# Attention score matmuls grouped into PSUM banks by operand start partition, and a two-value issue interval for attention chunks

A Trainium2 kernel in Tile, reviewed for correctness before it was run.

## The reference

~~~python
import jax
import jax.numpy as jnp
from jax import lax
import numpy as np
D_MODEL = 1024
BATCH = 1
SEQ = 256
DEPTH = 2
HEAD_DIM = 64
MLA_HEADS = 6
MLA_NOPE = 64
MLA_ROPE = 32
MLA_V = 64
MLA_Q_RANK = 256
MLA_KV_RANK = 128
ROPE_THETA = 10000.0
MLA_Q_BLOCK = 128
MOBA_HEADS = 6
MOBA_BLOCK = 256
MOBA_TOPK = 3
MOBA_Q_CHUNK = 32
DIL_PATTERNS = ((128, 1), (512, 4), (2048, 16))
DIL_GROUP_HEADS = 4
DIL_HEADS = DIL_GROUP_HEADS * len(DIL_PATTERNS)
N_ALIBI = DIL_HEADS + MOBA_HEADS
N_BRANCHES = 3
D_FF = 2816
NORM_EPS = 1e-6
NEG_INF = -1e30
MLA_IN = MLA_Q_RANK + MLA_KV_RANK + MLA_ROPE
MOBA_IN = 3 * MOBA_HEADS * HEAD_DIM
DIL_IN = 3 * DIL_HEADS * HEAD_DIM
GATE_IN = N_BRANCHES * D_MODEL
IN_COLS = MLA_IN + MOBA_IN + DIL_IN + GATE_IN
MLA_OUT = MLA_HEADS * MLA_V
MOBA_OUT = MOBA_HEADS * HEAD_DIM
DIL_OUT = DIL_GROUP_HEADS * HEAD_DIM
kernel_name = 'hybrid_mla_moba_dilated_block'
def rms_norm(x, gain):
    xf = x.astype(jnp.float32)
    y = xf * lax.rsqrt(jnp.mean(xf * xf, axis=-1, keepdims=True) + NORM_EPS)
    return (y * gain.astype(jnp.float32)).astype(x.dtype)
def swiglu(h, w_gate, w_up, w_down):
    a = jnp.einsum('bsd,df->bsf', h, w_gate)
    u = jnp.einsum('bsd,df->bsf', h, w_up)
    return jnp.einsum('bsf,fd->bsd', jax.nn.silu(a) * u, w_down)
def alibi_slopes():
    return 2.0 ** (-8.0 * jnp.arange(1, N_ALIBI + 1, dtype=jnp.float32) / N_ALIBI)
def rope_tables(seq):
    pos = jnp.arange(seq, dtype=jnp.float32)
    inv = ROPE_THETA ** (-jnp.arange(0, MLA_ROPE, 2, dtype=jnp.float32) / MLA_ROPE)
    ang = pos[:, None] * inv[None, :]
    return jnp.cos(ang), jnp.sin(ang)
def apply_rope(t, cos, sin):
    cos = cos.astype(t.dtype)
    sin = sin.astype(t.dtype)
    t1, t2 = jnp.split(t, 2, axis=-1)
    return jnp.concatenate([t1 * cos - t2 * sin, t1 * sin + t2 * cos], axis=-1)
def mla_attention(h_cq, h_ckv, h_krope, q_norm, w_uq, kv_norm, w_ukv):
    B, S, _ = h_cq.shape
    cos, sin = rope_tables(S)
    c_q = rms_norm(h_cq, q_norm)
    q = jnp.einsum('bsr,rk->bsk', c_q, w_uq).reshape(B, S, MLA_HEADS, MLA_NOPE + MLA_ROPE)
    q = jnp.concatenate([q[..., :MLA_NOPE], apply_rope(q[..., MLA_NOPE:], cos[:, None], sin[:, None])], axis=-1)
    c_kv = rms_norm(h_ckv, kv_norm)
    kv = jnp.einsum('bsr,rk->bsk', c_kv, w_ukv).reshape(B, S, MLA_HEADS, MLA_NOPE + MLA_V)
    k_rope = apply_rope(h_krope, cos, sin)
    k = jnp.concatenate([kv[..., :MLA_NOPE], jnp.broadcast_to(k_rope[:, :, None, :], (B, S, MLA_HEADS, MLA_ROPE))], axis=-1)
    v = kv[..., MLA_NOPE:]
    q, k, v = (t.transpose(0, 2, 1, 3) for t in (q, k, v))
    scale = (MLA_NOPE + MLA_ROPE) ** -0.5
    nb = S // MLA_Q_BLOCK
    q_blocks = q.reshape(B, MLA_HEADS, nb, MLA_Q_BLOCK, MLA_NOPE + MLA_ROPE).transpose(2, 0, 1, 3, 4)
    kpos = jnp.arange(S)
    def block(args):
        qi, i = args
        s = jnp.einsum('bhqd,bhkd->bhqk', qi, k).astype(jnp.float32) * scale
        qpos = i * MLA_Q_BLOCK + jnp.arange(MLA_Q_BLOCK)
        s = jnp.where(kpos[None, :] <= qpos[:, None], s, NEG_INF)
        p = jax.nn.softmax(s, axis=-1).astype(v.dtype)
        return jnp.einsum('bhqk,bhkd->bhqd', p, v)
    o = lax.map(block, (q_blocks, jnp.arange(nb)))
    return o.transpose(1, 0, 3, 2, 4).reshape(B, S, MLA_OUT)
def moba_attention(q, k, v, slopes):
    B, H, S, D = q.shape
    nb = -(-S // MOBA_BLOCK)
    sp = nb * MOBA_BLOCK
    pad = ((0, 0), (0, 0), (0, sp - S), (0, 0))
    qp, kp, vp = (jnp.pad(t, pad) for t in (q, k, v))
    kb = kp.reshape(B, H, nb, MOBA_BLOCK, D)
    vb = vp.reshape(B, H, nb, MOBA_BLOCK, D)
    k_mean = jnp.mean(kb, axis=3)
    k_sel_n = min(MOBA_TOPK, nb)
    scale = D ** -0.5
    bi = jnp.arange(B)[:, None, None, None]
    hi = jnp.arange(H)[None, :, None, None]
    blk_ids = jnp.arange(nb)
    offs = jnp.arange(MOBA_BLOCK)
    slope5 = slopes[None, :, None, None, None]
    def chunk(c):
        start = c * MOBA_Q_CHUNK
        qc = lax.dynamic_slice_in_dim(qp, start, MOBA_Q_CHUNK, axis=2)
        b_own = start // MOBA_BLOCK
        tpos = start + jnp.arange(MOBA_Q_CHUNK)
        gate = jnp.einsum('bhqd,bhnd->bhqn', qc, k_mean).astype(jnp.float32)
        gate = jnp.where(blk_ids < b_own, gate, NEG_INF)
        _, idx = lax.top_k(gate, k_sel_n)
        sel_ok = idx < b_own
        k_sel = kb[bi, hi, idx]
        v_sel = vb[bi, hi, idx]
        s_sel = jnp.einsum('bhqd,bhqnpd->bhqnp', qc, k_sel).astype(jnp.float32) * scale
        kpos_sel = idx[..., None] * MOBA_BLOCK + offs
        dist_sel = (tpos[None, None, :, None, None] - kpos_sel).astype(jnp.float32)
        s_sel = jnp.where(sel_ok[..., None], s_sel - slope5 * dist_sel, NEG_INF)
        k_own = lax.dynamic_index_in_dim(kb, b_own, axis=2, keepdims=False)
        v_own = lax.dynamic_index_in_dim(vb, b_own, axis=2, keepdims=False)
        kpos_own = b_own * MOBA_BLOCK + offs
        dist_own = (tpos[:, None] - kpos_own[None, :]).astype(jnp.float32)
        s_own = jnp.einsum('bhqd,bhpd->bhqp', qc, k_own).astype(jnp.float32) * scale
        s_own = jnp.where(dist_own >= 0, s_own - slopes[None, :, None, None] * dist_own, NEG_INF)
        n_sel = k_sel_n * MOBA_BLOCK
        s = jnp.concatenate([s_sel.reshape(B, H, MOBA_Q_CHUNK, n_sel), s_own], axis=-1)
        p = jax.nn.softmax(s, axis=-1).astype(v.dtype)
        p_sel = p[..., :n_sel].reshape(B, H, MOBA_Q_CHUNK, k_sel_n, MOBA_BLOCK)
        p_own = p[..., n_sel:]
        return (jnp.einsum('bhqnp,bhqnpd->bhqd', p_sel, v_sel)
                + jnp.einsum('bhqp,bhpd->bhqd', p_own, v_own))
    o = lax.map(chunk, jnp.arange(sp // MOBA_Q_CHUNK))
    return o.transpose(1, 0, 3, 2, 4).reshape(B, sp, H * D)[:, :S]
def dilated_group_attention(q, k, v, window, dilation, slopes):
    B, H, S, D = q.shape
    L = window // dilation
    span = dilation * L
    P = -(-S // span) * span
    M = P // dilation
    nbk = M // L
    def to_blocks(t):
        t = jnp.pad(t, ((0, 0), (0, 0), (0, P - S), (0, 0)))
        return t.reshape(B, H, M, dilation, D).transpose(0, 1, 3, 2, 4).reshape(B, H, dilation, nbk, L, D)
    def window_keys(t):
        prev = jnp.pad(t[:, :, :, :-1], ((0, 0), (0, 0), (0, 0), (1, 0), (0, 0), (0, 0)))
        return jnp.concatenate([prev, t], axis=4)
    qb = to_blocks(q)
    kw = window_keys(to_blocks(k))
    vw = window_keys(to_blocks(v))
    s = jnp.einsum('bhrnqd,bhrnkd->bhrnqk', qb, kw).astype(jnp.float32) * (D ** -0.5)
    steps = L + jnp.arange(L)[:, None] - jnp.arange(2 * L)[None, :]
    band = (steps >= 0) & (steps <= L)
    before_start = (jnp.arange(nbk)[:, None, None] == 0) & (jnp.arange(2 * L) < L)[None, None, :]
    valid = band[None] & ~before_start
    dist = (steps * dilation).astype(jnp.float32)
    s = jnp.where(valid, s - slopes[None, :, None, None, None, None] * dist, NEG_INF)
    m = jnp.max(s, axis=-1, keepdims=True)
    e = jnp.exp(s - m)
    den = jnp.sum(e, axis=-1)
    o = jnp.einsum('bhrnqk,bhrnkd->bhrnqd', (e / den[..., None]).astype(v.dtype), vw)
    lse = m[..., 0] + jnp.log(den)
    o = o.reshape(B, H, dilation, M, D).transpose(0, 1, 3, 2, 4).reshape(B, H, P, D)[:, :, :S]
    lse = lse.reshape(B, H, dilation, M).transpose(0, 1, 3, 2).reshape(B, H, P)[:, :, :S]
    return o, lse
def hybrid_mixer(h, w_in, q_norm, w_uq, kv_norm, w_ukv, w_br_mla, w_br_moba, w_br_dil, w_out):
    B, S, _ = h.shape
    proj = jnp.einsum('bsd,dk->bsk', h, w_in)
    i0 = MLA_Q_RANK
    i1 = i0 + MLA_KV_RANK
    i2 = i1 + MLA_ROPE
    i3 = i2 + MOBA_IN
    i4 = i3 + DIL_IN
    h_cq, h_ckv, h_kr, h_moba, h_dil, h_gate = jnp.split(proj, [i0, i1, i2, i3, i4], axis=-1)
    slopes = alibi_slopes()
    a = mla_attention(h_cq, h_ckv, h_kr, q_norm, w_uq, kv_norm, w_ukv)
    mqkv = h_moba.reshape(B, S, 3, MOBA_HEADS, HEAD_DIM).transpose(2, 0, 3, 1, 4)
    b = moba_attention(mqkv[0], mqkv[1], mqkv[2], slopes[DIL_HEADS:])
    dqkv = h_dil.reshape(B, S, 3, DIL_HEADS, HEAD_DIM).transpose(2, 0, 3, 1, 4)
    outs, lses = [], []
    for g, (window, dilation) in enumerate(DIL_PATTERNS):
        hs = slice(g * DIL_GROUP_HEADS, (g + 1) * DIL_GROUP_HEADS)
        o_g, l_g = dilated_group_attention(dqkv[0][:, hs], dqkv[1][:, hs], dqkv[2][:, hs], window, dilation, slopes[hs])
        outs.append(o_g)
        lses.append(l_g)
    alpha = jax.nn.softmax(jnp.stack(lses), axis=0)
    c = jnp.einsum('gbhs,gbhsd->bhsd', alpha.astype(outs[0].dtype), jnp.stack(outs))
    c = c.transpose(0, 2, 1, 3).reshape(B, S, DIL_OUT)
    gates = jax.nn.sigmoid(h_gate).reshape(B, S, N_BRANCHES, D_MODEL)
    merged = (gates[:, :, 0] * jnp.einsum('bsk,kd->bsd', a, w_br_mla)
              + gates[:, :, 1] * jnp.einsum('bsk,kd->bsd', b, w_br_moba)
              + gates[:, :, 2] * jnp.einsum('bsk,kd->bsd', c, w_br_dil))
    return jnp.einsum('bsd,de->bse', merged, w_out)
def setup_inputs(seed: int = 0) -> dict:
    key = jax.random.key(seed)
    ks = jax.random.split(key, 20)
    def nrm(k, shape, fan_in):
        return jax.random.normal(k, shape, jnp.float32) * (fan_in ** -0.5)
    def gain(k, shape):
        return 1.0 + 0.01 * jax.random.normal(k, shape, jnp.float32)
    return {
        'x': jax.random.normal(ks[0], (BATCH, SEQ, D_MODEL), jnp.float32),
        'ffn1_norm': gain(ks[1], (DEPTH, D_MODEL)),
        'ffn1_w_gate': nrm(ks[2], (DEPTH, D_MODEL, D_FF), D_MODEL),
        'ffn1_w_up': nrm(ks[3], (DEPTH, D_MODEL, D_FF), D_MODEL),
        'ffn1_w_down': nrm(ks[4], (DEPTH, D_FF, D_MODEL), D_FF),
        'mix_norm': gain(ks[5], (DEPTH, D_MODEL)),
        'w_in': nrm(ks[6], (DEPTH, D_MODEL, IN_COLS), D_MODEL),
        'q_norm': gain(ks[7], (DEPTH, MLA_Q_RANK)),
        'w_uq': nrm(ks[8], (DEPTH, MLA_Q_RANK, MLA_HEADS * (MLA_NOPE + MLA_ROPE)), MLA_Q_RANK),
        'kv_norm': gain(ks[9], (DEPTH, MLA_KV_RANK)),
        'w_ukv': nrm(ks[10], (DEPTH, MLA_KV_RANK, MLA_HEADS * (MLA_NOPE + MLA_V)), MLA_KV_RANK),
        'w_br_mla': nrm(ks[11], (DEPTH, MLA_OUT, D_MODEL), MLA_OUT),
        'w_br_moba': nrm(ks[12], (DEPTH, MOBA_OUT, D_MODEL), MOBA_OUT),
        'w_br_dil': nrm(ks[13], (DEPTH, DIL_OUT, D_MODEL), DIL_OUT),
        'w_out': nrm(ks[14], (DEPTH, D_MODEL, D_MODEL), D_MODEL),
        'ffn2_norm': gain(ks[15], (DEPTH, D_MODEL)),
        'ffn2_w_gate': nrm(ks[16], (DEPTH, D_MODEL, D_FF), D_MODEL),
        'ffn2_w_up': nrm(ks[17], (DEPTH, D_MODEL, D_FF), D_MODEL),
        'ffn2_w_down': nrm(ks[18], (DEPTH, D_FF, D_MODEL), D_FF),
        'final_norm': gain(ks[19], (D_MODEL,)),
    }
def reference(x, ffn1_norm, ffn1_w_gate, ffn1_w_up, ffn1_w_down, mix_norm, w_in, q_norm, w_uq,
              kv_norm, w_ukv, w_br_mla, w_br_moba, w_br_dil, w_out, ffn2_norm, ffn2_w_gate,
              ffn2_w_up, ffn2_w_down, final_norm):
    for l in range(DEPTH):
        x = x + 0.5 * swiglu(rms_norm(x, ffn1_norm[l]), ffn1_w_gate[l], ffn1_w_up[l], ffn1_w_down[l])
        x = x + hybrid_mixer(rms_norm(x, mix_norm[l]), w_in[l], q_norm[l], w_uq[l], kv_norm[l], w_ukv[l],
                             w_br_mla[l], w_br_moba[l], w_br_dil[l], w_out[l])
        x = x + 0.5 * swiglu(rms_norm(x, ffn2_norm[l]), ffn2_w_gate[l], ffn2_w_up[l], ffn2_w_down[l])
    return rms_norm(x, final_norm)
_drawn_inputs = setup_inputs
def setup_inputs(seed=0):
    import zlib
    import numpy as np
    out = dict(_drawn_inputs(seed))
    spreads = {}
    factors = {'ffn1_norm': 8.0,
     'mix_norm': 8.0,
     'q_norm': 8.0,
     'kv_norm': 8.0,
     'ffn2_norm': 8.0,
     'final_norm': 5.682}
    for name, (base, spread) in spreads.items():
        noise = np.random.default_rng([zlib.crc32(name.encode()), seed]).standard_normal(out[name].shape)
        drawn = base * np.exp(spread * noise) if base else spread * noise
        out[name] = jnp.asarray(drawn.astype(out[name].dtype))
    for name, factor in factors.items():
        out[name] = (out[name] * factor).astype(out[name].dtype)
    return out
~~~

## The kernel before

This version failed with a data race:

~~~text
PsumBankConflict: PSUM bank conflict (core 0): PE WRITE(mx_0_sbmoba000_3057) and the earlier PE WRITE(mx_0_sbmoba000_3057) both use PSUM bank 7, partitions 0-31, and nothing orders them: the earlier instruction is PE instruction #1800 and engine PE is only synchronized with PE instructions through #1758. PSUM collision: two Tensor Engine matmuls from different row tiles (stationary operands at SBUF partitions 0 and 64, tiling mode 64x128) write the same PSUM bank quadrant (partitions 0-127 and 0-127) without ordering. The PE array runs different row tiles of one tiling mode concurrently; on trn2 this is NRT error 1004 (PSUM_COLLISION) at 4 or more fp32 columns per matmul and silently wrong sums at 1-2 columns. Order the two with a semaphore wait, or put them on different banks. (neuron-cc's scheduler fences such pairs, in a pass concourse does not run; Tile serializes the accesses to each PSUM bank.)
Prior Instruction I-3058 :  PE Matmult out=[dt.float32@mx_0_sbmoba000_3057_set:[[512, 128], [1, 128]]] in=[dt.float32@mx_0_mqk1T_2769_set+256:[[512, 64], [1, 128]], dt.float32@mx_0_mqk0T_2575_set:[[512, 64], [1, 128]]] start_tensor_calc=True stop_tensor_calc=True tile_size=(64, 128) tile_position=(0, 0) 
[cut]
~~~

~~~python
import heapq
from contextlib import ExitStack
import numpy as np
import concourse.bass as bass
import concourse.tile as tile
from concourse import mybir
from concourse._compat import with_exitstack
F32 = mybir.dt.float32
F32R = mybir.dt.float32r
AF = mybir.ActivationFunctionType
ALU = mybir.AluOpType
AX = mybir.AxisListType
P = 128
S = 256
D = 1024
KT = D // P
NT = S // P
DEPTH = 2
D_FF = 2816
FT = D_FF // P
HD = 64
MLA_H, MLA_NOPE, MLA_ROPE, MLA_V = 6, 64, 32, 64
MLA_QK = MLA_NOPE + MLA_ROPE
Q_RANK, KV_RANK = 256, 128
MOBA_H = 6
DIL_G, DIL_GH = 3, 4
DIL_H = DIL_G * DIL_GH
DIL_PATTERNS = ((128, 1), (512, 4), (2048, 16))
N_ALIBI = DIL_H + MOBA_H
MLA_IN = Q_RANK + KV_RANK + MLA_ROPE
MOBA0 = MLA_IN
DIL0 = MOBA0 + 3 * MOBA_H * HD
GATE0 = DIL0 + 3 * DIL_H * HD
EPS = 1e-6
ROPE_THETA = 10000.0
FAR = 1e36
NEG = -1e30
SLOPES = [2.0 ** (-8.0 * (i + 1) / N_ALIBI) for i in range(N_ALIBI)]
CHUNK = 1024
PIECE = 512
SCR = 1024
ORDERED = {mybir.EngineType.PE, mybir.EngineType.Activation, mybir.EngineType.DVE}
WARM = 6
RING = 7
PACE = 2.3
LAG = 4
STEP = 6.0
NTAB = 5
def tables():
    tab = np.zeros((P, NTAB, 3 * P), np.float32)
    for t in range(NT):
        q = (t * P + np.arange(P))[:, None]
        k = np.arange((t + 1) * P)[None, :]
        d = q - k
        cols = slice(0, P) if t == 0 else slice(P, 3 * P)
        tab[:, 0, cols] = np.where(d >= 0, 0.0, NEG)
        tab[:, 1, cols] = np.where(d >= 0, d, FAR)
        for g, (window, dil) in enumerate(DIL_PATTERNS):
            ok = (d >= 0) & (d % dil == 0) & (d <= window)
            tab[:, 2 + g, cols] = np.where(ok, d, FAR)
    pos = np.arange(S, dtype=np.float32)
    inv = np.float32(ROPE_THETA) ** (-np.arange(0, MLA_ROPE, 2, dtype=np.float32) / np.float32(MLA_ROPE))
    ang = (pos[:, None] * inv[None, :].astype(np.float32)).astype(np.float32)
    c, s = np.cos(ang), np.sin(ang)
    rot = np.stack([np.concatenate([c, c], 1), np.concatenate([s, s], 1)], 1)
    rot = rot.reshape(NT, P, 2, MLA_ROPE).transpose(1, 0, 2, 3)
    return {
        "tab": tab,
        "rot": np.ascontiguousarray(rot, dtype=np.float32),
        "eye": np.eye(P, dtype=np.float32),
    }
@with_exitstack
def block_kernel(ctx: ExitStack, tc: tile.TileContext, a: dict, c: dict, out: bass.AP):
    nc = tc.nc
    PS = bass.MemoryType.PSUM
    const = ctx.enter_context(tc.tile_pool(name="const", bufs=1))
    wraw = ctx.enter_context(tc.tile_pool(name="wraw", bufs=5))
    whl = ctx.enter_context(tc.tile_pool(name="whl", bufs=RING))
    row = ctx.enter_context(tc.tile_pool(name="row", bufs=3))
    small = ctx.enter_context(tc.tile_pool(name="small", bufs=4))
    ps = ctx.enter_context(tc.tile_pool(name="ps", bufs=1, space=PS))
    def acc_bank(name):
        return ps.tile([P, 512], F32, tag="acc", name=name, bufs=4)
    def tp_bank(name):
        return ps.tile([P, 4, P], F32, tag="tp", name=name, bufs=2)
    def s_bank(name):
        return ps.tile([P, 512], F32, tag="s", name=name, bufs=2)
    def row_tile(name):
        return row.tile([P, D], F32, tag="row", name=name)
    def half_cols(h):
        return slice(h * 512, (h + 1) * 512)
    def rows(t):
        return slice(t * P, (t + 1) * P)
    clock = [0.0, 0]
    later = []
    made = set()
    def spend(us):
        clock[0] += us
    def defer(us, fn):
        clock[1] += 1
        heapq.heappush(later, (clock[0] + us, clock[1], fn))
    def need(*keys):
        while not all(k in made for k in keys):
            heapq.heappop(later)[2]()
    def transpose(o, src):
        nc.tensor.transpose(o, src, ident)
        spend(0.11)
    def mm3(o, st, mv, first, last):
        (sh, sl), (mh, ml) = st, mv
        nc.tensor.matmul(o, sh, mh, start=first, stop=False)
        nc.tensor.matmul(o, sl, mh, start=False, stop=False)
        nc.tensor.matmul(o, sh, ml, start=False, stop=last)
        spend(3 * (max(256, o.shape[-1]) / 2400 + 0.003))
        load_some()
        while later and later[0][0] <= clock[0]:
            heapq.heappop(later)[2]()
    def high(hi, src):
        nc.scalar.activation(hi, src, AF.Copy)
    def low(lo, src, hi):
        nc.vector.tensor_tensor(lo, src, hi.bitcast(F32), op=ALU.subtract)
    def split(hi, lo, src):
        high(hi, src)
        low(lo, src, hi)
    def table(func):
        nc.scalar.activation(early, mhalf, func)
    x_src = a["x"][0]
    x = [const.tile([P, D], F32, name=f"x{t}") for t in range(NT)]
    ident = const.tile([P, P], F32, name="ident")
    rot = const.tile([P, NT, 2, MLA_ROPE], F32, name="rot")
    tab = const.tile([P, NTAB, 3 * P], F32, name="tab")
    mhalf = const.tile([P, 2], F32, name="mhalf")
    zeros = const.tile([P, 256], F32, name="zeros")
    early = const.tile([P, 2], F32, name="early")
    def gain_tile(src, n, name, tag):
        g = small.tile([P, n], F32, tag=tag, name=name, bufs=1)
        nc.sync.dma_start(g, bass.AP(tensor=src.tensor, offset=src.offset, ap=[[0, P], [1, n]]))
        return g
    def x_in(t):
        nc.sync.dma_start(x[t], x_src[rows(t), :])
    chunks, where, queues = [], {}, ([], [])
    loaded, uses, held = {}, {}, [0, 0]
    pools = [whl, None]
    pace = [None]
    def plan(name, w, nk, c0, n, times, own=0, start=0):
        step = max(1, CHUNK // n)
        for i in range(0, nk, step):
            m = min(step, nk - i)
            c = len(chunks)
            for k in range(m):
                where[name, i + k] = c, k
            chunks.append((f"{name}_{i}", w[i * P:(i + m) * P, c0:c0 + n].rearrange("(k p) n -> p k n", p=P), m * n))
            uses[c] = m * times
            j = i // step - (-(-nk // step) - own)
            if j >= 0:
                queues[1].append((c, c - j + start + 2 * j, name))
            else:
                queues[0].append(c)
    def load(c, ring):
        name, src, n = chunks[c]
        raw = wraw.tile([P, CHUNK], F32, tag="raw", name=f"{name}_r")
        hi = pools[ring].tile([P, CHUNK], F32R, tag="hi", name=f"{name}_h")
        lo = pools[ring].tile([P, CHUNK], F32R, tag="lo", name=f"{name}_l")
        nc.sync.dma_start(raw[:, :n].rearrange("p (k n) -> p k n", k=src.shape[1]), src)
        cuts = [(o, min(n, o + PIECE)) for o in range(0, n, PIECE)]
        todo = [lambda o=o, e=e: high(hi[:, o:e], raw[:, o:e]) for o, e in cuts]
        todo += [lambda o=o, e=e: low(lo[:, o:e], raw[:, o:e], hi[:, o:e]) for o, e in cuts]
        def until(m):
            while len(todo) > m:
                todo.pop(0)()
        size = PIECE / 1200 + 0.1
        for m in range(len(todo) - 1, -1, -1):
            defer(size * (2 * len(cuts) - 1 - m), lambda m=m: until(m))
        until(2 * len(cuts) - 1)
        loaded[c] = hi, lo, lambda: until(0), ring
        held[ring] += 1
        return n
    def own_due():
        return queues[1] and queues[1][0][2] == own_open[0] and held[1] < own_open[1] and (not queues[0] or queues[0][0] > queues[1][0][1])
    own_open = [None, 0]
    def load_some():
        if pace[0] is None or clock[0] < pace[0]:
            return
        if own_due():
            n = load(queues[1].pop(0)[0], 1)
        elif queues[0] and held[0] < RING:
            n = load(queues[0].pop(0), 0)
        else:
            return
        pace[0] = max(pace[0], clock[0] - 1.0) + PACE * n / CHUNK
    def part(name, k):
        c, j = where[name, k]
        while c not in loaded:
            if queues[1] and queues[1][0][0] == c:
                load(queues[1].pop(0)[0], 1)
            else:
                assert held[0] < RING, name
                load(queues[0].pop(0), 0)
        hi, lo, finish, ring = loaded[c]
        finish()
        uses[c] -= 1
        if not uses[c]:
            held[ring] -= 1
        n = chunks[c][1].shape[2]
        return [w[:, j * n:(j + 1) * n] for w in (hi, lo)]
    def transposed(name):
        th = const.tile([P, KT, S], F32R, tag="xTh", name=f"{name}_Th")
        tl = const.tile([P, KT, S], F32R, tag="xTl", name=f"{name}_Tl")
        return th, tl
    def norm(name, gain_src, gain=None, last=None):
        st = {}
        def half_done(t, h):
            if "g" not in st:
                st["g"] = gain or gain_tile(gain_src, D, f"{name}_g", "gain")
                if last is None:
                    nT[name] = transposed(name)
            if h == 0:
                st[t] = row_tile(f"{name}_xs{t}"), small.tile([P, 2], F32, tag="ss", name=f"{name}_ss{t}"), \
                    small.tile([P, 1], F32, tag="rstd", name=f"{name}_r{t}")
            defer(0.7, lambda: square(t, h))
        def square(t, h):
            xs, ss, r = st[t]
            nc.scalar.activation(xs[:, half_cols(h)], x[t][:, half_cols(h)], AF.Square, scale=D ** -0.5, accum_out=ss[:, h:h + 1])
            if h == 1:
                defer(0.7, lambda: root(t))
        def root(t):
            xs, ss, r = st[t]
            nc.vector.scalar_tensor_tensor(ss[:, 0:1], ss[:, 0:1], EPS, ss[:, 1:2], op0=ALU.add, op1=ALU.add)
            nc.gpsimd.tensor_tensor(r, ss[:, 0:1], mhalf[:, 0:1], op=ALU.pow)
            defer(0.7, lambda: scaled(t))
        def scaled(t):
            xs, ss, r = st[t]
            for h in range(2):
                nc.vector.scalar_tensor_tensor(xs[:, half_cols(h)], x[t][:, half_cols(h)], r, st["g"][:, half_cols(h)], op0=ALU.mult, op1=ALU.mult)
                if last is not None:
                    last(t, h, xs)
                else:
                    defer(0.8 + 0.7 * h, lambda h=h: turn(t, h))
            made.add((name, t, "rows"))
        def turn(t, h):
            tp = tp_bank(f"{name}_tp{t}{h}")
            for k in range(4):
                kk = h * 4 + k
                transpose(tp[:, k, :], st[t][0][:, kk * P:(kk + 1) * P])
            defer(0.3, lambda: parts_of(t, h, tp))
        def parts_of(t, h, tp):
            th, tl = nT[name]
            split(th[:, h * 4:h * 4 + 4, rows(t)], tl[:, h * 4:h * 4 + 4, rows(t)], tp)
            made.add((name, t, h))
            if t == 1 and h == 1:
                table(AF.Exp if name.startswith("mx") else AF.Silu)
        return half_done
    def ffn(name, done, opening=None, opened=None):
        xTh, xTl = nT[name]
        with ExitStack() as ctx2:
            fp = ctx2.enter_context(tc.tile_pool(name=f"{name}_p", bufs=1))
            hTh = fp.tile([P, FT, S], F32R, tag="hTh", name=f"{name}_hTh")
            hTl = fp.tile([P, FT, S], F32R, tag="hTl", name=f"{name}_hTl")
            pools[1] = ctx2.enter_context(tc.tile_pool(name=f"{name}_own", bufs=LAG))
            own_open[:] = [f"{name}_d", LAG]
            def glu(g, u, nm, then, key):
                s = fp.tile([P, 512], F32, tag="s", name=f"{nm}_s", bufs=2)
                h = fp.tile([P, 512], F32, tag="h", name=f"{nm}_h", bufs=2)
                n = g.shape[-1]
                def silu():
                    nc.scalar.activation(s[:, :n], g, AF.Silu)
                    defer(0.2 + n / 1200, times)
                def times():
                    nc.vector.tensor_tensor(h[:, :n], s[:, :n], u, op=ALU.mult)
                    defer(0.2 + n / 960, lambda: (then(h[:, :n]), made.add(key)))
                defer(0.25, silu)
            for t in range(NT):
                ab = acc_bank(f"{name}_b0{t}").rearrange("p (a b) -> p a b", a=2)
                for i in range(2):
                    for k in range(KT):
                        need((name, t, k // 4))
                        mm3(ab[:, i, :], (xTh[:, k, rows(t)], xTl[:, k, rows(t)]), part(f"{name}_{'gu'[i]}0", k),
                            k == 0, k == KT - 1)
                    if opening and t == 0 and i == 0:
                        opening()
                def turn(t, h):
                    tp = tp_bank(f"{name}_b0tp{t}")
                    for k in range(2):
                        transpose(tp[:, k, :], h[:, k * P:(k + 1) * P])
                    defer(0.3, lambda: (split(hTh[:, 0:2, rows(t)], hTl[:, 0:2, rows(t)], tp[:, 0:2, :]), made.add((name, "hT", 0, t))))
                glu(ab[:, 0, :], ab[:, 1, :], f"{name}_b0{t}", lambda h, t=t: turn(t, h), (name, "h", 0, t))
            if opening:
                opened()
            for j in range(1, D_FF // 256):
                banks = []
                for i in range(2):
                    b = acc_bank(f"{name}_b{j}_{i}")
                    bv = b.rearrange("p (a b) -> p a b", a=2)
                    for cc in range(2):
                        cs = slice(cc * P, (cc + 1) * P)
                        for k in range(KT):
                            w = part(f"{name}_{'gu'[i]}{j}", k)
                            mm3(bv[:, cc, :], [p[:, cs] for p in w], (xTh[:, k, :], xTl[:, k, :]), k == 0, k == KT - 1)
                    banks.append(b)
                def keep(j, h):
                    split(hTh[:, 2 * j:2 * j + 2, :].rearrange("p a b -> p (a b)"),
                          hTl[:, 2 * j:2 * j + 2, :].rearrange("p a b -> p (a b)"), h)
                glu(banks[0], banks[1], f"{name}_b{j}", lambda h, j=j: keep(j, h), (name, "h", j))
            keys = [[(name, "hT", 0, t) for t in range(NT)]] * 2 + [[(name, "h", k // 2)] for k in range(2, FT)]
            rows_out(f"{name}_d", [(hTh[:, k, :], hTl[:, k, :]) for k in range(FT)], lambda t, i: keys[i], 0.5, done)
    def rows_out(name, st, keys, scale, done):
        acc = {}
        n = len(st)
        def update(t, h):
            hs = half_cols(h)
            nc.vector.scalar_tensor_tensor(x[t][:, hs], acc[t][h], scale, x[t][:, hs], op0=ALU.mult, op1=ALU.add)
            done(t, h)
        def go(t, ii):
            if t not in acc:
                acc[t] = [acc_bank(f"{name}_a{t}{h}") for h in range(2)]
            for i in ii:
                need(*keys(t, i))
            for h in range(2):
                hs = half_cols(h)
                for i in ii:
                    hi, lo = part(name, i)
                    mm3(acc[t][h], (st[i][0][:, rows(t)], st[i][1][:, rows(t)]), (hi[:, hs], lo[:, hs]), i == 0, i == n - 1)
                if n - 1 in ii:
                    defer(0.2, lambda h=h: update(t, h))
        for s in range(n + LAG):
            for t in range(NT):
                i = s - LAG * t
                if 0 <= i < n - 2:
                    go(t, [i])
                elif i == n - 1:
                    go(t, [n - 2, n - 1])
    def mixer(l, name, done):
        xTh, xTl = nT[name]
        with tc.tile_pool(name=f"{name}_p", bufs=1) as mp, ExitStack() as ctx2:
            ap = ctx2.enter_context(tc.tile_pool(name=f"{name}_a", bufs=1))
            v = [ap.tile([P, (MLA_H + MOBA_H + DIL_H) * HD], F32, name=f"{name}_v{t}") for t in range(NT)]
            gates = [mp.tile([P, 3, D], F32, name=f"{name}_gates{t}") for t in range(NT)]
            oTh = mp.tile([P, KT, S], F32R, name=f"{name}_oTh")
            oTl = mp.tile([P, KT, S], F32R, name=f"{name}_oTl")
            def pair(nm, dt=F32):
                return mp.tile([P, 2, S], dt, tag="pair", name=f"{name}_{nm}", bufs=10)
            def wide(nm, dt=F32):
                return ap.tile([P, 3 * S], dt, tag="wide", name=f"{name}_{nm}", bufs=4)
            cTh, cTl = [wide(f"cT{i}", F32R).rearrange("p (k s) -> p k s", k=3) for i in range(2)]
            qmT = [pair(f"qmT{i}")[:MLA_QK] for i in range(3)]
            kmT = [pair(f"kmT{i}")[:MLA_QK] for i in range(3)]
            def by_rows(t, w, n, o, ks=range(KT)):
                for k in ks:
                    need((name, t, k // 4))
                    mm3(o[:, :n], (xTh[:, k, rows(t)], xTl[:, k, rows(t)]), part(f"{name}_{w}", k), k == 0, k == KT - 1)
            def copy(o, src):
                nc.scalar.activation(o, src, AF.Copy)
            queue = []
            going = [False]
            def pump():
                going[0] = bool(queue)
                if queue:
                    queue.pop(0)()
                    defer(STEP, pump)
            def attend(t, nm, heads, scale, o0):
                nk = (t + 1) * P
                tcols = slice(0, P) if t == 0 else slice(P, 3 * P)
                ng, H = len(heads[0]), len(heads)
                G = 1 if ng > 1 else 3 - t
                st = {}
                def scores(h0, hs):
                    if h0 == 0:
                        st["den"] = small.tile([P, 8], F32, tag="den", name=f"{name}_den{nm}{t}")
                        st["ob"] = acc_bank(f"{name}_ob{nm}{t}")
                    n = len(hs)
                    sp = wide(f"sp{nm}{t}{h0}")
                    spv = sp[:, :n * ng * nk].rearrange("p (h g k) -> p h g k", h=n, g=ng)
                    spf = sp[:, :n * ng * nk].rearrange("p (h k) -> p h k", h=n)
                    nb = small.tile([P, 4], F32, tag="nb", name=f"{name}_nb{nm}{t}{h0}")
                    todo = []
                    ig = [(i, g) for i in range(n) for g in range(ng)]
                    for b0 in range(0, len(ig), 4 - 2 * t):
                        sv = s_bank(f"{name}_sb{nm}{t}{h0}{b0}").rearrange("p (j k) -> p j k", k=nk)
                        for j, (i, g) in enumerate(ig[b0:b0 + 4 - 2 * t]):
                            q, k = hs[i][g][:2]
                            nc.tensor.matmul(sv[:, j, :], q[:, rows(t)], k[:, :nk], start=True, stop=True)
                            spend(0.216 * (t + 1))
                            todo.append((i, g, sv[:, j, :]))
                    def mask():
                        for i, g, s in todo:
                            slope, tb = hs[i][g][2:4]
                            nc.vector.scalar_tensor_tensor(spv[:, i, g, :], tab[:, tb, tcols], -slope / scale, s, op0=ALU.mult, op1=ALU.add)
                        nc.vector.tensor_reduce(nb[:, :n], spf, axis=AX.X, op=ALU.max)
                        nc.vector.tensor_scalar(nb[:, :n], nb[:, :n], -scale, None, op0=ALU.mult)
                        defer(0.3 + 0.2 * len(todo) + n * ng * nk / 480, exp)
                    def exp():
                        for i in range(n):
                            nc.scalar.activation(spf[:, i, :], spf[:, i, :], AF.Exp, bias=nb[:, i:i + 1], scale=scale,
                                                 accum_out=st["den"][:, h0 + i:h0 + i + 1])
                        made.add((name, nm, t, "e", h0))
                        blocks = [(i, g, kb) for i in range(n) for g in range(ng) for kb in range(t + 1)]
                        groups = [blocks[b0:b0 + 4] for b0 in range(0, len(blocks), 4)]
                        for m, bl in enumerate(groups):
                            defer(0.7 + 0.2 * n + n * ng * nk / 1200 + 0.6 * m, lambda m=m, bl=bl: turn(h0, hs, spv, m, bl, m == len(groups) - 1))
                    defer(0.2, mask)
                    made.add((name, nm, t, "s", h0))
                def turn(h0, hs, spv, m, bl, end):
                    tp = tp_bank(f"{name}_pt{nm}{t}{h0}{m}")
                    for j, (i, g, kb) in enumerate(bl):
                        transpose(tp[:, j, :], spv[:, i, g, kb * P:(kb + 1) * P])
                    pt = ap.tile([P, 4, P], F32, tag="pt", name=f"{name}_ptS{nm}{t}{h0}{m}", bufs=3)
                    defer(0.2, lambda: out_of_bank(h0, hs, pt, tp, bl, end))
                def out_of_bank(h0, hs, pt, tp, bl, end):
                    copy(pt[:, :len(bl), :], tp[:, :len(bl), :])
                    defer(0.9, lambda: values(h0, hs, pt, bl, end))
                def values(h0, hs, pt, bl, end):
                    for j, (i, g, kb) in enumerate(bl):
                        vc = hs[i][g][4]
                        nc.tensor.matmul(st["ob"][:, (h0 + i) * HD:(h0 + i + 1) * HD], pt[:, j, :], v[kb][:, vc:vc + HD],
                                         start=(g == 0 and kb == 0), stop=(g == ng - 1 and kb == t))
                        spend(0.11)
                    if end and h0 + len(hs) == H:
                        defer(0.3, over)
                def over():
                    den = st["den"]
                    nc.vector.reciprocal(den[:, :H], den[:, :H])
                    on = ap.tile([P, MLA_H * HD], F32, tag="cn", name=f"{name}_on{nm}{t}", bufs=2)
                    nc.vector.tensor_tensor(on[:, :H * HD].rearrange("p (h d) -> p h d", h=H),
                                            st["ob"][:, :H * HD].rearrange("p (h d) -> p h d", h=H),
                                            den[:, :H, None].to_broadcast([P, H, HD]), op=ALU.mult)
                    defer(0.9, lambda: out_turn(on))
                def out_turn(on):
                    n = H * HD // P
                    tp = tp_bank(f"{name}_ot{nm}{t}")
                    for j in range(n):
                        transpose(tp[:, j, :], on[:, j * P:(j + 1) * P])
                    k0 = o0 // P
                    defer(0.3, lambda: (split(oTh[:, k0:k0 + n, rows(t)], oTl[:, k0:k0 + n, rows(t)], tp[:, :n, :]), made.add((name, nm, t))))
                for h0 in range(0, H, G):
                    queue.append(lambda h0=h0: scores(h0, heads[h0:h0 + G]))
                if not going[0]:
                    pump()
            def half(p, i):
                return p[64 * i:64 * i + 64, :]
            gq = gain_tile(a["q_norm"][l], Q_RANK, f"{name}_gq", "gq")
            gkv = gain_tile(a["kv_norm"][l], KV_RANK, f"{name}_gkv", "gkv")
            kr = [ap.tile([P, 1, MLA_ROPE], F32, tag="kr", name=f"{name}_kr{t}", bufs=2) for t in range(NT)]
            def latent(t, o):
                cq, ckv = o[:, :Q_RANK], o[:, Q_RANK:Q_RANK + KV_RANK]
                cn = ap.tile([P, Q_RANK + KV_RANK], F32, tag="cn", name=f"{name}_cn{t}", bufs=2)
                ss = small.tile([P, 2], F32, tag="ss", name=f"{name}_ssc{t}")
                r = small.tile([P, 2], F32, tag="rc", name=f"{name}_rc{t}")
                def square():
                    nc.scalar.activation(cn[:, :Q_RANK], cq, AF.Square, accum_out=ss[:, 0:1])
                    nc.scalar.activation(cn[:, Q_RANK:], ckv, AF.Square, accum_out=ss[:, 1:2])
                    copy(kr[t][:, 0, :], o[:, Q_RANK + KV_RANK:MLA_IN])
                    defer(0.6, root)
                def root():
                    for i, w in enumerate((Q_RANK, KV_RANK)):
                        nc.vector.tensor_scalar(ss[:, i:i + 1], ss[:, i:i + 1], 1.0 / w, EPS, op0=ALU.mult, op1=ALU.add)
                    nc.gpsimd.tensor_tensor(r, ss, mhalf, op=ALU.pow)
                    defer(0.7, scaled)
                def scaled():
                    nc.vector.scalar_tensor_tensor(cn[:, :Q_RANK], cq, r[:, 0:1], gq, op0=ALU.mult, op1=ALU.mult)
                    nc.vector.scalar_tensor_tensor(cn[:, Q_RANK:], ckv, r[:, 1:2], gkv, op0=ALU.mult, op1=ALU.mult)
                    defer(0.7, turn)
                def turn():
                    tp = tp_bank(f"{name}_ctp{t}")
                    for k in range(3):
                        transpose(tp[:, k, :], cn[:, k * P:(k + 1) * P])
                    defer(0.3, lambda: (split(cTh[:, :, rows(t)], cTl[:, :, rows(t)], tp[:, 0:3, :]), made.add((name, "c", t))))
                defer(0.2, square)
            def rope(t, dst, src, n, nm):
                A = ap.tile([P, MLA_H, MLA_ROPE], F32, tag="ropeA", name=f"{nm}_A")
                B = ap.tile([P, MLA_H, MLA_ROPE], F32, tag="ropeB", name=f"{nm}_B")
                H = MLA_ROPE // 2
                nc.vector.tensor_tensor(A[:, :n], src, rot[:, t, 0:1, :].to_broadcast([P, n, MLA_ROPE]), op=ALU.mult)
                nc.vector.tensor_tensor(B[:, :n], src, rot[:, t, 1:2, :].to_broadcast([P, n, MLA_ROPE]), op=ALU.mult)
                nc.vector.tensor_tensor(dst[:, :, :H], A[:, :n, :H], B[:, :n, H:], op=ALU.subtract)
                nc.vector.tensor_tensor(dst[:, :, H:], B[:, :n, :H], A[:, :n, H:], op=ALU.add)
            mla_heads = [[(qmT[h // 2][:, h % 2, :], kmT[h // 2][:, h % 2, :], -MLA_QK ** -0.5, 0, h * HD)] for h in range(MLA_H)]
            def widen(t):
                need((name, "c", t))
                qn, kn = [wide(f"{n}{t}")[:, :MLA_H * MLA_QK].rearrange("p (h d) -> p h d", h=MLA_H) for n in ("qn", "kn")]
                def q_out(h, o):
                    copy(qn[:, 3 * h:3 * h + 3, :].rearrange("p a b -> p (a b)"), o[:, :288])
                def kv_out(h, o):
                    ov = o[:, :384].rearrange("p (a b) -> p a b", a=3)
                    copy(kn[:, 3 * h:3 * h + 3, :MLA_NOPE], ov[:, :, :MLA_NOPE])
                    nc.vector.tensor_copy(v[t][:, h * 192:(h + 1) * 192].rearrange("p (a b) -> p a b", a=3), ov[:, :, MLA_NOPE:])
                def turned():
                    rope(t, qn[:, :, MLA_NOPE:], qn[:, :, MLA_NOPE:], MLA_H, f"{name}_rq{t}")
                    rope(t, kr[t], kr[t], 1, f"{name}_rk{t}")
                    nc.vector.tensor_copy(kn[:, :, MLA_NOPE:], kr[t].to_broadcast([P, MLA_H, MLA_ROPE]))
                    todo = [(nm, h0, h1, src, dst) for nm, src, dst in (("q", qn, qmT), ("k", kn, kmT)) for h0, h1 in ((0, 4), (4, 6))]
                    for i, args in enumerate(todo):
                        defer(2.6 + 0.8 * i, lambda args=args: turn(*args))
                def turn(nm, h0, h1, src, dst):
                    tp = tp_bank(f"{name}_tpm{nm}{t}{h0}")
                    for h in range(h0, h1):
                        transpose(tp[:MLA_QK, h - h0, :], src[:, h, :])
                    defer(0.3, lambda: turned_out(nm, h0, h1, dst, tp))
                def turned_out(nm, h0, h1, dst, tp):
                    for i in range(h0, h1, 2):
                        (copy if nm == "q" else nc.vector.tensor_copy)(dst[i // 2][:, :, rows(t)], tp[:MLA_QK, i - h0:i - h0 + 2, :])
                    if nm == "k" and h1 == MLA_H:
                        made.add((name, "qk", t))
                        defer(0.5, lambda: attend(t, "mla", mla_heads, MLA_QK ** -0.5, 0))
                for h in range(2):
                    o = acc_bank(f"{name}_oq{t}{h}")
                    for k in range(2):
                        mm3(o[:, :288], (cTh[:, k, rows(t)], cTl[:, k, rows(t)]), [w[:, h * 288:(h + 1) * 288] for w in part(f"{name}_uq", k)], k == 0, k == 1)
                    defer(0.2, lambda h=h, o=o: q_out(h, o))
                    o = acc_bank(f"{name}_okv{t}{h}")
                    mm3(o[:, :384], (cTh[:, 2, rows(t)], cTl[:, 2, rows(t)]), [w[:, h * 384:(h + 1) * 384] for w in part(f"{name}_ukv", 0)], True, True)
                    defer(0.2, lambda h=h, o=o: kv_out(h, o))
                defer(0.8, turned)
            om = [acc_bank(f"{name}_omla{t}") for t in range(NT)]
            ov = [acc_bank(f"{name}_omv{t}") for t in range(NT)]
            by_rows(0, "mla", MLA_IN, om[0])
            latent(0, om[0])
            by_rows(0, "mv", MOBA_H * HD, ov[0], range(6))
            by_rows(1, "mla", MLA_IN, om[1])
            latent(1, om[1])
            by_rows(0, "mv", MOBA_H * HD, ov[0], range(6, KT))
            by_rows(1, "mv", MOBA_H * HD, ov[1])
            for t in range(NT):
                defer(0.2, lambda t=t: copy(v[t][:, 384:768], ov[t][:, :384]))
            widen(0)
            def qk_unit(nm):
                b = acc_bank(f"{name}_o{nm}")
                bv = b.rearrange("p (a b) -> p a b", a=2)
                for cc in range(2):
                    cs = slice(cc * P, (cc + 1) * P)
                    for k in range(KT):
                        mm3(bv[:, cc, :], [p[:, cs] for p in part(f"{name}_{nm}", k)], (xTh[:, k, :], xTl[:, k, :]), k == 0, k == KT - 1)
                sb = pair(f"{nm}T")
                defer(0.2, lambda: (copy(sb, bv), made.add((name, nm))))
                return [sb[:, 0, :], sb[:, 1, :]]
            mqk = qk_unit("mqk0")
            widen(1)
            mqk += [p for i in range(1, 3) for p in qk_unit(f"mqk{i}")]
            moba_heads = [[(half(mqk[h // 2], h % 2), half(mqk[3 + h // 2], h % 2), SLOPES[DIL_H + h], 1, 384 + h * HD)] for h in range(MOBA_H)]
            need((name, "qk", 0), (name, "qk", 1), (name, "mqk2"))
            defer(0.8, lambda: [attend(t, "moba", moba_heads, HD ** -0.5, 384) for t in range(NT)])
            for i in range(2):
                for t in range(NT):
                    o = acc_bank(f"{name}_odv{i}{t}")
                    by_rows(t, f"dv{i}", 384, o)
                    defer(0.2, lambda i=i, t=t, o=o: copy(v[t][:, 768 + 384 * i:768 + 384 * (i + 1)], o[:, :384]))
            dqk = []
            for i in range(6):
                if i == 1:
                    need((name, "mla", 1, "s", 4))
                dqk += qk_unit(f"dqk{i}")
            dil_heads = [[(half(dqk[2 * g + i // 2], i % 2), half(dqk[6 + 2 * g + i // 2], i % 2), SLOPES[g * DIL_GH + i], 2 + g,
                           768 + (g * DIL_GH + i) * HD) for g in range(DIL_G)] for i in range(DIL_GH)]
            need((name, "dqk5"))
            defer(0.8, lambda: [attend(t, "dil", dil_heads, HD ** -0.5, 768) for t in range(NT)])
            last_exp = (name, "dil", 1, "e", DIL_GH - 1)
            raw_gates = []
            def gate_out(t, j, o):
                g = gates[t][:, j // 2, half_cols(j % 2)]
                if last_exp in made:
                    nc.scalar.activation(g, o, AF.Sigmoid)
                else:
                    copy(g, o)
                    raw_gates.append(g)
                made.add((name, "gate", t, j))
            def gate(j, t):
                o = acc_bank(f"{name}_og{j}{t}")
                by_rows(t, f"gate{j}", 512, o)
                defer(0.2, lambda: gate_out(t, j, o))
            for j in range(4):
                for t in range(NT):
                    gate(j, t)
            need(last_exp, *[(name, "gate", t, j) for t in range(NT) for j in range(4)])
            for i, g in enumerate(raw_gates):
                defer(0.3 * i, lambda g=g: nc.scalar.activation(g, g, AF.Sigmoid))
            defer(0.3 * len(raw_gates), lambda: made.add((name, "gates")))
            need(*[(name, nm, t) for nm in ("mla", "moba", "dil") for t in range(NT)])
            ctx2.close()
            own = ctx2.enter_context(tc.tile_pool(name=f"{name}_own", bufs=3))
            pools[1], own_open[:] = own, [f"{name}_o", 3]
            mT = [[pair(f"mT{i}{j}", F32R) for j in range(2)] for i in range(KT // 2)]
            def gated(t, b, h, o):
                need((name, "gates"))
                if b == 2:
                    need((name, "gate", t, 4 + h))
                hs = half_cols(h)
                m, g = gates[t][:, 0, hs], gates[t][:, b, hs]
                nc.vector.tensor_tensor(g, o, g, op=ALU.mult)
                if b:
                    nc.vector.tensor_tensor(m, m, g, op=ALU.add)
                if b == 2:
                    defer(1.5, lambda: turn(t, h))
            def turn(t, h):
                tp = tp_bank(f"{name}_mtp{t}{h}")
                for k in range(4):
                    kk = 4 * h + k
                    transpose(tp[:, k, :], gates[t][:, 0, kk * P:(kk + 1) * P])
                defer(0.3, lambda: parts_of(t, h, tp))
            def parts_of(t, h, tp):
                for i in range(2):
                    split(mT[2 * h + i][0][:, :, rows(t)], mT[2 * h + i][1][:, :, rows(t)], tp[:, 2 * i:2 * i + 2, :])
                made.add((name, "m", t, h))
            def branch(t, b):
                k0, nk = ((0, 3), (3, 3), (6, 2))[b]
                acc = [acc_bank(f"{name}_br{t}{b}{h}") for h in range(2)]
                for k in range(nk):
                    hi, lo = part(f"{name}_br{b}", k)
                    for h in range(2):
                        hs = half_cols(h)
                        mm3(acc[h], (oTh[:, k0 + k, rows(t)], oTl[:, k0 + k, rows(t)]), (hi[:, hs], lo[:, hs]), k == 0, k == nk - 1)
                        if k == nk - 1:
                            defer(0.2, lambda h=h: gated(t, b, h, acc[h]))
            for b in range(2):
                for t in range(NT):
                    branch(t, b)
            for t in range(NT):
                gate(4, t)
            gate(5, 0)
            branch(0, 2)
            gate(5, 1)
            branch(1, 2)
            rows_out(f"{name}_o", [(mT[k // 2][0][:, k % 2, :], mT[k // 2][1][:, k % 2, :]) for k in range(KT)],
                     lambda t, i: [(name, "m", t, i // 4)], 1.0, done)
    nT = {}
    layers = [(kind, l) for l in range(DEPTH) for kind in ("f1", "mx", "f2")]
    norms = {"f1": "ffn1_norm", "mx": "mix_norm", "f2": "ffn2_norm"}
    for kind, l in layers:
        nm = f"{kind}_{l}"
        if kind == "mx":
            w = a["w_in"][l]
            plan(f"{nm}_mla", w, KT, 0, MLA_IN, 2)
            plan(f"{nm}_mv", w, KT, MOBA0 + 2 * MOBA_H * HD, MOBA_H * HD, 2)
            plan(f"{nm}_uq", a["w_uq"][l], 2, 0, MLA_H * MLA_QK, 4)
            plan(f"{nm}_ukv", a["w_ukv"][l], 1, 0, MLA_H * 2 * HD, 4)
            for i in range(3):
                plan(f"{nm}_mqk{i}", w, KT, MOBA0 + 256 * i, 256, 2)
            for i in range(2):
                plan(f"{nm}_dv{i}", w, KT, DIL0 + 2 * DIL_H * HD + 384 * i, 384, 2)
            for i in range(6):
                plan(f"{nm}_dqk{i}", w, KT, DIL0 + 256 * i, 256, 2)
            for b, n in enumerate(("w_br_mla", "w_br_moba", "w_br_dil")):
                for i in ((0, 1, 2, 3), (), (4, 5))[b]:
                    plan(f"{nm}_gate{i}", w, KT, GATE0 + 512 * i, 512, 2)
                plan(f"{nm}_br{b}", a[n][l], a[n].shape[1] // P, 0, D, 2)
            plan(f"{nm}_o", a["w_out"][l], KT, 0, D, 4, own=3, start=-11)
        else:
            wg, wu, wd = (a[f"{'ffn1' if kind == 'f1' else 'ffn2'}_w_{n}"][l] for n in ("gate", "up", "down"))
            for j in range(D_FF // 256):
                plan(f"{nm}_g{j}", wg, KT, 256 * j, 256, 2)
                plan(f"{nm}_u{j}", wu, KT, 256 * j, 256, 2)
            plan(f"{nm}_d", wd, FT, 0, D, 4, own=LAG, start=-10)
    nc.vector.memset(mhalf, -0.5)
    nc.vector.memset(zeros, 0.0)
    x_in(0)
    first_gain = gain_tile(a["ffn1_norm"][0], D, "first_g", "gain")
    nc.sync.dma_start(ident, c["eye"])
    table(AF.Square)
    heat = acc_bank("heat")
    for _ in range(WARM):
        nc.tensor.matmul(heat[:, :256], zeros[:, :P], zeros, start=True, stop=True)
    first = norm("f1_0", None, first_gain)
    first(0, 0)
    first(0, 1)
    need(("f1_0", 0, 0), ("f1_0", 0, 1))
    def second():
        x_in(1)
        first(1, 0)
        first(1, 1)
        need(("f1_0", 1, "rows"))
    def opened():
        pace[0] = clock[0]
        nc.sync.dma_start(rot, c["rot"])
        nc.sync.dma_start(tab, c["tab"])
    def write(t, h, rows_):
        (nc.sync, nc.scalar)[h].dma_start(out[0, rows(t), half_cols(h)], rows_[:, half_cols(h)])
        made.add(("written", t, h))
    for i, (kind, l) in enumerate(layers):
        if i + 1 < len(layers):
            k2, l2 = layers[i + 1]
            done = norm(f"{k2}_{l2}", a[norms[k2]][l2])
        else:
            done = norm("last", a["final_norm"], last=write)
        if kind == "mx":
            mixer(l, f"mx_{l}", done)
        else:
            ffn(f"{kind}_{l}", done, *((second, opened) if i == 0 else ()))
        if i + 1 < len(layers):
            need((f"{k2}_{l2}", 0, 0))
        else:
            need(*[("written", t, h) for t in range(NT) for h in range(2)])
_INS = ["x", "ffn1_norm", "ffn1_w_gate", "ffn1_w_up", "ffn1_w_down", "mix_norm", "w_in", "q_norm", "w_uq", "kv_norm",
        "w_ukv", "w_br_mla", "w_br_moba", "w_br_dil", "w_out", "ffn2_norm", "ffn2_w_gate", "ffn2_w_up", "ffn2_w_down",
        "final_norm"]
def build(arrays):
    import concourse.bacc as bacc
    nc = bacc.Bacc("TRN2", target_bir_lowering=False, num_devices=1, dynamic_dma_scratch_size=SCR)
    consts = tables()
    args = {n: nc.dram_tensor(f"in_{n}", v.shape, F32, kind="ExternalInput").ap() for n, v in arrays.items()}
    cargs = {n: nc.dram_tensor(f"c_{n}", v.shape, F32, kind="ExternalInput").ap() for n, v in consts.items()}
    o = nc.dram_tensor("out_0", (1, S, D), F32, kind="ExternalOutput").ap()
    with tile.TileContext(nc) as tc, tc.manual_schedule(engines=ORDERED):
        block_kernel(tc, args, cargs, o)
    feed = {f"in_{n}": v for n, v in arrays.items()} | {f"c_{n}": v for n, v in consts.items()}
    return nc, feed
def kernel(**inputs):
    from concourse.bass_utils import run_bass_kernel_spmd
    arrays = {n: np.ascontiguousarray(inputs[n]) for n in _INS}
    nc, feed = build(arrays)
    r = run_bass_kernel_spmd(nc, [feed], core_ids=[0])
    return r.results[0]["out_0"]
~~~

## The change

The score matmuls of one attention chunk are issued in two passes, one for heads whose query and key start at SBUF partition 0 and one for heads that start at partition 64. Each pass takes its own "s" banks, so one PSUM bank never receives two unordered matmuls from different row tiles. The interval between attention chunks becomes a pair: 6 µs of modelled time while eight or more chunks are queued, and 5 µs otherwise. The shorter interval should let the attention work keep pace with the projections it is interleaved with.

~~~diff
--- before.py
+++ after.py
@@ -43,9 +43,9 @@
 WARM = 6
 RING = 7
 PACE = 2.3
 LAG = 4
-STEP = 6.0
+STEP = 6.0, 5.0
 NTAB = 5
 def tables():
     tab = np.zeros((P, NTAB, 3 * P), np.float32)
     for t in range(NT):
@@ -354,9 +354,9 @@
             def pump():
                 going[0] = bool(queue)
                 if queue:
                     queue.pop(0)()
-                    defer(STEP, pump)
+                    defer(STEP[len(queue) < 8], pump)
             def attend(t, nm, heads, scale, o0):
                 nk = (t + 1) * P
                 tcols = slice(0, P) if t == 0 else slice(P, 3 * P)
                 ng, H = len(heads[0]), len(heads)
@@ -372,15 +372,17 @@
                     spf = sp[:, :n * ng * nk].rearrange("p (h k) -> p h k", h=n)
                     nb = small.tile([P, 4], F32, tag="nb", name=f"{name}_nb{nm}{t}{h0}")
                     todo = []
                     ig = [(i, g) for i in range(n) for g in range(ng)]
-                    for b0 in range(0, len(ig), 4 - 2 * t):
-                        sv = s_bank(f"{name}_sb{nm}{t}{h0}{b0}").rearrange("p (j k) -> p j k", k=nk)
-                        for j, (i, g) in enumerate(ig[b0:b0 + 4 - 2 * t]):
-                            q, k = hs[i][g][:2]
-                            nc.tensor.matmul(sv[:, j, :], q[:, rows(t)], k[:, :nk], start=True, stop=True)
-                            spend(0.216 * (t + 1))
-                            todo.append((i, g, sv[:, j, :]))
+                    for lower in (0, 64):
+                        some = [x for x in ig if hs[x[0]][x[1]][0].base_partition() == lower]
+                        for b0 in range(0, len(some), 4 - 2 * t):
+                            sv = s_bank(f"{name}_sb{nm}{t}{h0}{lower}{b0}").rearrange("p (j k) -> p j k", k=nk)
+                            for j, (i, g) in enumerate(some[b0:b0 + 4 - 2 * t]):
+                                q, k = hs[i][g][:2]
+                                nc.tensor.matmul(sv[:, j, :], q[:, rows(t)], k[:, :nk], start=True, stop=True)
+                                spend(0.216 * (t + 1))
+                                todo.append((i, g, sv[:, j, :]))
                     def mask():
                         for i, g, s in todo:
                             slope, tb = hs[i][g][2:4]
                             nc.vector.scalar_tensor_tensor(spv[:, i, g, :], tab[:, tb, tcols], -slope / scale, s, op0=ALU.mult, op1=ALU.add)
~~~

## The check

The check is the build for the chip, then a run in the instruction-level simulator with its race detector on. The run must end, and the outputs must be finite and agree with the reference within bounds. The ways it can end:

A. it passes
B. a data race: two accesses to the same memory (SBUF, PSUM or DRAM) that nothing orders, a PSUM bank conflict among them
C. a semaphore race: a wait that different increments can meet, or an increment or clear that is not ordered with a wait and can change what the wait sees
D. deadlock or hang: instructions wait on each other for ever, whether the build finds the cycle, the simulator stops, or the run times out
E. NaN or inf turns up in an output or on the way
F. wrong values: finite, but they differ from the reference by more than the check allows
G. a read of memory that was never written or still holds another tile's data, or an access out of bounds
H. the build refuses the kernel: no space, an operand or instruction that the hardware rules do not allow, or a check of the builder such as low-precision accumulation
I. the chip stops the program with an error

## The review, before the run

**Row tiles within a bank.** The old conflict came from MoBA heads 0 and 1, at partitions 0 and 64, sharing one "s" tile. `half(p, i)` gives only bases 0 and 64, and MLA operands are `[:MLA_QK]`, base 0. Thus `for lower in (0, 64)` covers every item once, and each `sv` belongs to one row tile. No other matmul has a 64-row operand: `values`, the transposes and `mm3` contract over 128 rows.

**Row tiles across bank reuse.** A bank may hold a row-0 tile and later a row-64 tile. Every matmul's slice goes into `todo`, and `mask` reads each slice on DVE. The next tile in that slot waits for those reads, and each read waited for its matmul. That path orders PE against its own earlier write.

**"s" slots, `bufs=2`.** A chunk must not need three banks, because `mask` is emitted after all its matmuls.
- MLA: t=0 has 3 heads, 4 per bank, one bank. t=1 has 2 heads, 2 per bank, one bank.
- MoBA t=0: three heads of alternating parity split 2+1, two banks.
- MoBA t=1: heads h0 and h0+1 split 1+1, two banks.
- Dilated: the three groups of one head share `i % 2`. t=0 takes one bank; t=1 has 3 items at 2 per bank, two banks.

The maximum is two. The mask is deferred 0.2 and the next pump at least 5.0 from the same clock, and the heap pops in time order. Mask k therefore precedes scores k+1 in the code, also when `need` drains the heap with the clock standing still.

**Chunk interval.** `STEP[len(queue) < 8]` indexes the tuple with a bool, which is legal; `STEP` has no other use. The slowest chunk is dilated t=1: exp about 2.7 after the scores, second turn near 5, values near 6.5. At 5.0 two chunks overlap by a little.
- "wide" (4): two `sp` tiles are live. In the MLA phase, by the second chunk `cTh` and `cTl` are finished, leaving `qn1`, `kn1` and at most two `sp`.
- "pt" (3): a chunk uses at most two, and its values run well before the next chunk's copies.
- "tp" (2): `out_turn` falls about 2.6 into the next chunk, before that chunk's turns near 4.2.
- "nb" and "den" (4 each): at most two live.
- "pair" (10): `need((name, "mla", 1, "s", 4))` still stands before `dqk1`.
- Weight ring: `part` is called only from the main line, in an unchanged order. Only prefetch timing moves.

**Accumulation in `ob`.** A start flag clears bits over the whole bank (the Trainium skill, "PSUM — Partial Sum Buffer"), so head groups must not interleave. Blocks are ordered by head, group, key block. A dilated t=1 head spans two `values` calls about 0.6 apart; the next head's start is about 5 later.

**Layout and values.** Regrouping changes only the order of `todo`. Each entry keeps its (i, g), and `spv[:, i, g, :]` is fully written before `tensor_reduce`. Only written bank columns are read. Masks stay finite: 1e36 × 8 × 0.74 is about 6e36. Joint softmax over the three groups equals the reference's lse-weighted mixture. With one MoBA block, only the causal own block survives.

**Semaphores.** MoBA now issues row tile 0, then 64, back to back in different banks. The Trainium skill, "TensorE: Matmul & The Clock Gate", says matmuls complete in program order, so a count on PE still names one instruction.

**Least trust.** First, the changed interval reorders PE, ACT and DVE streams under `manual_schedule`, and a slot cycle would stop the build. The counts show none. Second, `base_partition()` is called on slices of tiles not yet placed; it must return 0 or 64 at that time. Third, the earlier run stopped at the first MoBA chunk, so later stages lack evidence from that run.

A 79%, B 5%, C 2%, D 5%, E 1%, F 3%, G 1%, H 3%, I 1%.

Forecast: A.

## The result

The version passed the check.

## Why

**Row tiles in one bank.** The earlier run decides this. Its message names `mx_0_sbmoba000_3057`; the old name pattern `sb{nm}{t}{h0}{b0}` reads as MoBA, t=0, h0=0, b0=0. That bank took heads 0, 1 and 2, whose operands start at partitions 0, 64 and 0. The message reports stationary operands at partitions 0 and 64 with nothing ordering their writes. It gives two remedies: a semaphore wait, or different banks.

The new line `some = [x for x in ig if hs[x[0]][x[1]][0].base_partition() == lower]` takes the second remedy. Each `s_bank` tile is now filled from one value of `lower`. MLA operands all start at 0, and the three groups of one dilated head share `i % 2`, so only MoBA chunks had mixed row tiles.

Slicing `ig` instead of `some` in the inner loop would have put both row tiles back in one bank. Leaving 64 out of `(0, 64)` would have left the odd heads' part of `spv` unwritten before `tensor_reduce` reads it. Neither was run.

**The same bank, reused by the other row tile.** With `bufs=2`, a bank passes from row tile 0 to row tile 64 and back. Each slice goes into `todo`, and `mask` reads it on DVE. The next tile in that slot waits for those reads, and each read waited for its matmul. PE is thereby ordered after its own earlier write.

**Banks per chunk.**
- MLA uses one bank per chunk.
- MoBA t=0 splits 2+1 and uses two.
- MoBA t=1 splits 1+1 and uses two.
- Dilated t=0 puts three items in one bank.
- Dilated t=1 puts 2+1 in two banks.

No chunk needs more than the two slots.

**The shorter interval.** `defer(STEP[len(queue) < 8], pump)` gives 5.0 while fewer than eight chunks remain and 6.0 otherwise. For dilated t=1 the delays add up as follows: mask 0.2, exp 2.7, turns 4.2 and 4.8, values up to about 5.9. The next chunk's scores are due no earlier than 5.0, so each mask precedes the next chunk's scores, and the "wide", "pt" and "tp" tiles overlap by little.

The "acc" tag, four slots, also carries `st["ob"]`. A tile gets its slot at its first write, which for `ob` is in `values`. By sums of the same kind over all chunk shapes, an `over` comes at most about 6.2 after the scores of its chunk, and the next `ob` is first written at about 9.2 or later. One `ob` is thus held at a time, beside the projections' banks.

**Accumulation in `ob`.** A start flag clears bits over the whole bank, so heads must not interleave there. `blocks` runs head by head, and the next chunk's `values` come about 5 µs of modelled time later.

**Not settled.** The two edits were run only together. No run shows whether the split alone passes, whether 5.0 helps speed, or how small the interval may become. The overlap figures are sums of modelled delays, not readings from a schedule. For these two edits together, the pass shows that the build found no slot deadlock, the race detector found no unordered pair, and the outputs agreed with the reference within the bounds.

## On a chip

The row-tile rule itself is stated for trn2 in the tool message, and the Trainium skill, "PSUM — Partial Sum Buffer", reports error 1004 or silently wrong sums where it is broken; the code now avoids the case by separate banks and DVE reads in between. A run on a chip and its real engine timings are not run, and nothing shown says whether the new interval makes the kernel faster.

## The review in hindsight

The forecast was right. The step that decided it was to follow the conflict past the obvious repair: "A bank may hold a row-0 tile and later a row-64 tile", closed by the reads that `mask` does on DVE. The count of two "s" banks per chunk closed the slot question for that tag.

Two flaws are real. In the interval section the review counted "wide", "pt", "tp", "nb", "den" and "pair" but not "acc", although `st["ob"]` takes an "acc" slot and the main line takes the others. The count comes out safe, but it was needed to close the deadlock suspicion.

The sentence "A chunk must not need three banks, because `mask` is emitted after all its matmuls" is also stronger than the code supports. Each `scalar_tensor_tensor` in `mask` reads one bank slice, so by data alone the reads of the first bank need nothing from a third. Whether the build would accept three is not run, and with a maximum of two it did not matter.

## What to carry to other kernels

When several matmuls share a PSUM bank, list the start partition of each stationary operand; two row tiles of one tiling mode that write the same PSUM bank quadrant need an ordering or separate banks, even though one engine issues both. After splitting them, check that reuse of a bank by the other row tile is ordered, as it is here through a reader on another engine. A split can raise the number of banks per step, so count it again against the pool for every shape of step. When an issue interval changes, count every tag the overlapping work touches, shared accumulator banks included.
